# A change to a kernel

A Trainium2 kernel in raw Bass. Each change is traced through the code before it is run; then its result is given, and at the end why.

## The inputs

From the reference program:

~~~python
D_MODEL = 1024
BATCH = 1
SEQ = 512
DEPTH = 1
CTX_LEN = 256
GRID_W = 64
GDN_HEADS = 4
GDN_HEAD_DIM = 128
GDN_WIDTH = GDN_HEADS * GDN_HEAD_DIM
CONV_W = 5
CHUNK = 64
ROPE_BASE = 10000.0
NA_HEADS = 8
NA_HEAD_DIM = 64
NA_WIDTH = NA_HEADS * NA_HEAD_DIM
NA_ROWS = 8
NA_COLS = 16
MIX_WIDTH = GDN_WIDTH + NA_WIDTH
IN_COLS = 4 * GDN_WIDTH + 4 * GDN_HEADS + 3 * NA_WIDTH
N_EXPERTS = 16
CAPACITY_FACTOR = 2
D_EXPERT = 1024
EPS = 1e-6
DEPTH_2 = 2
N_META = 16
D_MIX = D_MODEL
D_POOL = D_MIX // 4
D_CONV = D_MIX // 4
D_RET = D_MIX - D_POOL - D_CONV
POOL_WINDOWS = (2, 4, 8, 16)
N_POOL_GROUPS = len(POOL_WINDOWS)
POOL_GROUP = D_POOL // N_POOL_GROUPS
CONV_WIDTH = 31
RET_HEADS = 4
RET_HEAD_DIM = D_RET // RET_HEADS
D_FF = ((8 * D_MODEL // 3 + 63) // 64) * 64
D_IN = D_POOL + 2 * D_CONV + 4 * D_RET
DEEPNORM_ALPHA = (2.0 * DEPTH_2) ** 0.25
DEEPNORM_BETA = (8.0 * DEPTH_2) ** -0.25
LN_EPS = 1e-5
_drawn_inputs = setup_inputs
def setup_inputs(seed=0):
    out = dict(first_inputs(seed))
    for name, value in second_inputs(seed + 1).items():
        if name != "x":
            out[name + "_2"] = value
    return out
def setup_inputs(seed=0):
    import zlib
    import numpy as np
    out = dict(_drawn_inputs(seed))
    spreads = {}
    factors = {'b_mod': 3.33,
     'norm_ffn': 2.715,
     'a_log': 3.447,
     'gdn_norm': 3.768,
     'na_rpb': 8.0,
     'pool_scale_2': 5.206,
     'conv_db_2': 8.0,
     'conv_ln_g_2': 6.159,
     'conv_ln_b_2': 8.0,
     'ret_gn_g_2': 5.336}
    for name, (base, spread) in spreads.items():
        noise = np.random.default_rng([zlib.crc32(name.encode()), seed]).standard_normal(out[name].shape)
        drawn = base * np.exp(spread * noise) if base else spread * noise
        out[name] = __import__('jax').numpy.asarray(drawn.astype(out[name].dtype))
    for name, factor in factors.items():
        out[name] = (out[name] * factor).astype(out[name].dtype)
    return out
~~~

## The kernel

This version passes the check below. Parts that the changes do not touch are left out, as marked.

~~~python
import numpy as np
import concourse.bass as bass
from concourse import mybir
from contextlib import ExitStack
F32 = mybir.dt.float32
F32R = mybir.dt.float32r
U32 = mybir.dt.uint32
ALU = mybir.AluOpType
ACT = mybir.ActivationFunctionType
AX = mybir.AxisListType
P = 128
D = 1024
# ... lines 13 to 32 left out
L = T + NMETA
LH = L // 2
DFF = 2752
FT = -(-DFF // P)
W13C = FT // 2
GROUPS = [(0, 7), (7, 7), (14, FT - 14)]
# ... lines 39 to 116 left out
    out, at = {}, 0
# ... lines 118 to 123 left out
        self.arena, self.at, self.end, self.base = arena, start, end, base
# ... lines 125 to 142 left out
        at = sorted(s.num for s in self.held)
# ... lines 144 to 156 left out
def build(nc, A, out):
    with ExitStack() as ctx:
        def sem(name):
            return ctx.enter_context(nc.semaphore(name))
        TOTAL = 53100
# ... lines 162 to 167 left out
        E = dict(nc=nc, A=A, out=out, sem=sem, arena=arena, PS=PS, slots=slots, arrived=arrived,
                 used=used, TOTAL=TOTAL, arena_at=arena_at,
                 low=nc.alloc_sbuf_tensor_at("low", [P, RING * SLOT], F32, offset=arena_at))
        HIGH = RING * SLOT
# ... lines 172 to 174 left out
        E["rows"] = nc.dram_tensor("mod_rows", (2, D), F32, kind="Internal").ap()
# ... lines 176 to 181 left out
    sem = PhaseSems(nc)
# ... lines 183 to 186 left out
    B.at = RING * SLOT + HT_AT
# ... lines 188 to 194 left out
    B.at = ht_at + DK * NT * P
# ... lines 196 to 411 left out
def attention(E, V):
    nc, A, arena, PS, slots = (E[k] for k in ("nc", "A", "arena", "PS", "slots"))
    sem = V["sem"]
# ... lines 415 to 479 left out
    def split_low(dve, n, m):
        dve.wait_ge(wh, CHT * (n - MODR) + m + 1)
        nc.vector.tensor_tensor(slice_of(w_lo(n), m), slice_of(slot_of(n), m), slice_of(w_hi, m).bitcast(F32), ALU.subtract).then_inc(wl, 1)
# ... lines 483 to 490 left out
    with nc.Block("na_project") as block:
# ... lines 492 to 599 left out
        def _(dve):
# ... lines 601 to 607 left out
            for k in LO_V:
                dve.wait_ge(h_sb, KORD.index(k) + 1)
                nc.vector.tensor_tensor(hg_lo[:, k, :], hg[:, k, :], hg_hi[:, k, :].bitcast(F32), ALU.subtract).then_inc(hl_v, 1)
# ... lines 611 to 613 left out
            for g in range(len(groups)):
# ... lines 615 to 618 left out
                if g == 2:
                    for half in range(2):
                        dve.wait_ge(ch_a, half + 1)
                        ks = slice(4 * half, 4 * half + 4)
                        nc.vector.tensor_tensor(hc_lo[:, ks, :], hc[:, ks, :], hc_hi[:, ks, :].bitcast(F32), ALU.subtract).then_inc(cl_v, 1)
                first, second = mod_step(g)
                if second is not None:
# ... lines 626 to 636 left out
                if first is not None:
# ... lines 638 to 643 left out
        def _(pool):
            for k in LO_P:
                pool.wait_ge(h_sb, KORD.index(k) + 1)
                nc.gpsimd.tensor_tensor(hg_lo[:, k, :], hg[:, k, :], hg_hi[:, k, :].bitcast(F32), ALU.subtract).then_inc(hl_p, 1)
# ... lines 648 to 677 left out
    sem = attend_sem
# ... lines 679 to 687 left out
    def values(a, t):
        if t < TCT:
            return nv[:, t, :]
        t -= TCT
        if 0 < a < 3:
            return nvs_b if a - 1 + t == 2 else nvs_a[:, a - 1 + t, :]
        return (nv[:, TCT + t, :], None, None, nv[:, TCT + 2 + t, :])[a]
    with nc.Block("na_attend") as block:
        @block.sync
        def _(sp):
            V["sem"].clear(sp)
# ... lines 699 to 710 left out
        def _(pe):
            for i in range(N + LAG + 1):
# ... lines 713 to 740 left out
                if 0 <= j < N:
# ... lines 742 to 751 left out
                    for t in range(TCT + 2):
                        for e in range(2):
                            h = 2 * hp + e
                            last = nc.tensor.matmul(PS[e * DN:(e + 1) * DN, 7, 0:P], values(a, t)[:, h * DN:(h + 1) * DN],
# ... lines 756 to 758 left out
        def _(dve):
            for i in range(N + LAG + 2):
# ... lines 761 to 778 left out
                if i == N + 1:
                    n = MODR + 3
                    dve.wait_ge(ah, 1)
                    nc.vector.tensor_tensor(slice_of(w_lo(n), 0), slice_of(slot_of(n), 0), slice_of(w_hi, 0).bitcast(F32), ALU.subtract).then_inc(al, 1)
# ... lines 783 to 827 left out
    V["sem"].release()
# ... lines 829 to 834 left out
def delta_rule(E, V):
    nc, A, arena, PS, slots = (E[k] for k in ("nc", "A", "arena", "PS", "slots"))
    sem = PhaseSems(nc)
# ... lines 838 to 865 left out
        sem(x) for x in ("tk_ps", "tk_sb", "sq_sb", "ss_sb", "nrm_ready", "nrm_sqrt", "tok_ready", "pad_zero"))
# ... lines 867 to 890 left out
    def split_low(dve, gi):
# ... lines 892 to 894 left out
        nc.vector.tensor_tensor(slice_of(w_lo(n), m), slice_of(slot_of(n), m), slice_of(w_hi, m).bitcast(F32), ALU.subtract).then_inc(gw, 1)
# ... lines 896 to 933 left out
    NS, NLEV_X = NLEV, NLEV - 1
# ... lines 935 to 944 left out
    (g_sb, k_sb, dm_sb, am_sb, x0_sb, de_sb, ae_sb, lt_sb, vn_sb, o_cp, l_sb, xt0_sb, a_sb, x_sb, xt_sb, at_sb, s_sb, o_add,
     ks_sb, qs_sb, r_sb, sg_sb) = ([sem(f"{x}{d}") for d in range(2)] for x in (
         "g_sb", "k_sb", "dm_sb", "am_sb", "x0_sb", "de_sb", "ae_sb", "lt_sb", "vn_sb", "o_cp", "l_sb", "xt0_sb", "a_sb",
# ... lines 948 to 956 left out
    def spread_decay(pool, s):
        for d in range(2):
# ... lines 959 to 961 left out
            nc.gpsimd.tensor_tensor(B[d]["GD"], spread(g[:, t, d * HG:d * HG + HG], P), over(C[STRICT_G[d]], HG),
                                    ALU.mult).then_inc(g_sb[d], 1)
# ... lines 964 to 999 left out
    def decay(pe, s):
        for d in range(2):
            if s >= 2:
                pe.wait_ge(ks_sb[d], s - 1)
            pe.wait_ge(g_sb[d], s + 1)
# ... lines 1005 to 1650 left out
def experts(E, V):
    nc, A, arena, PS, slots = (E[k] for k in ("nc", "A", "arena", "PS", "slots"))
    sem = PhaseSems(nc)
# ... lines 1654 to 1702 left out
        sem(x) for x in ("ht_ps", "ht_sb", "lg_ps", "lg_ready", "aff_e", "aff_done", "aft_ps", "aft_sb", "code_done",
                         "ct_ps", "code_zero"))
    def load_expert_chunk(sp, n, s):
        sp.dma_start(slots[s], A["wts"][bass.ds(W1N + RING * n + s, 1), :, :].rearrange("a p n -> (a p) n")).then_inc(arrived[s], 16)
    with nc.Block("route") as block:
# ... lines 1708 to 1733 left out
        def _(pool):
            for x in (2, 3):
                pool.wait_ge(oh_a, 5 + x)
                nc.gpsimd.tensor_tensor(out_part(out_lo[1], x), out_raw(1, x), out_part(out_hi[1], x).bitcast(F32), ALU.subtract).then_inc(ol_p, 1)
# ... lines 1738 to 1844 left out
        def _(dve):
# ... lines 1846 to 1866 left out
            def out_low(hf, x):
                dve.wait_ge(oh_a, 4 * hf + x + 1)
                nc.vector.tensor_tensor(out_part(out_lo[hf], x), out_raw(hf, x), out_part(out_hi[hf], x).bitcast(F32), ALU.subtract).then_inc(ol_v, 1)
            def tile_low(t):
                dve.wait_ge(yh_a, 2 - t)
                nc.vector.tensor_tensor(of_tile(y_lo, t), of_tile(yT, t), of_tile(y_hi, t).bitcast(F32), ALU.subtract).then_inc(yl_v, 1)
# ... lines 1873 to 1890 left out
            nc.vector.tensor_tensor(aff, lg, spread(m4, NE), ALU.subtract).then_inc(lg_ready, 1)
# ... lines 1892 to 1926 left out
    GATE, UP = [HI, LO], [LO, HI]
# ... lines 1928 to 1938 left out
    with nc.Block("experts") as block:
# ... lines 1940 to 2106 left out
        def _(dve):
# ... lines 2108 to 2133 left out
            def pair(i, last=False):
# ... lines 2135 to 2154 left out
                for half in range(2):
                    dve.wait_ge(yh_sb, 2 * i + (half + 1))
                    lo, hi = half * 512, (half + 1) * 512
                    nc.vector.tensor_tensor(ye_lo[:, lo:hi], ye[:, lo:hi], ye_hi[:, lo:hi].bitcast(F32), ALU.subtract).then_inc(yl_sb, 1)
# ... lines 2159 to 2192 left out
ITEM = D // 2
FROM = (0, 1, 0, 2, None, 3, 1)
SUMMED = {4: 1, 3: 2, 2: 3, 6: 4}
CSIZE, PIECES = [], []
eighth = 0
PAIR = 3 * P
PLAIN = 7
PAIR_ORDER = (0, 1, 3, 2, 5, 4, PLAIN, 6)
ITEM_AT, SET_WIDTH = [], []
def add_chunk(pieces):
    global eighth
    at = 0
    for n, room in pieces:
        if room in (7, 8):
            size = ITEM if room == 7 else PAIR
            ITEM_AT.append({})
            SET_WIDTH.append(size)
            for x in range(7) if room == 7 else PAIR_ORDER:
                ITEM_AT[-1][x] = len(PIECES)
                start, m = (4 * PAIR, 2 * P) if x == PLAIN else (size * (FROM[x] or 0), size)
                PIECES.append((len(CSIZE), at + start, m, eighth % 8, (len(ITEM_AT) - 1, x)))
                eighth += 1
        else:
            while eighth % 2 or eighth % 8 + abs(room) > 8 or (room < 0 and eighth % 8 != 6):
                eighth += 1
            PIECES.append((len(CSIZE), at, n, eighth % 8, None))
# ... lines 2219 to 2226 left out
for kind in ("ffn", "mixer", "ffn"):
    assert eighth % 8 == 0
    if kind == "ffn":
        for f0, nf in GROUPS:
# ... lines 2231 to 2242 left out
            add_chunk([BOTH])
        for _ in range(2):
            add_chunk([SINGLE] * 2)
NS = len(PIECES)
NSETS = len(ITEM_AT)
SETS = NSEVEN + 2 * NPAIR
S_FFN = 6 + 7 * NSEVEN + 1 + 2 * NPAIR * 8 + DK
S_MIX = S_FFN
# ... lines 2251 to 2257 stand in the diff
def second_block(E):
    nc, A, PS, arrived = (E[k] for k in ("nc", "A", "PS", "arrived"))
    HIGH = RING * SLOT
    low, high = E["low"], E["high"]
    slots = [low[:, s * SLOT2:(s + 1) * SLOT2] for s in range(RAW)]
    sem = E["sem"]
    o2, n2 = offsets(table2())
    B, tab, res, lnin = E["high_map"], E["tab2"], E["res"], E["lnin"]
# ... lines 2266 to 2271 left out
    B.at = -(-B.at // 8) * 8
# ... lines 2273 to 2277 left out
    B.at = -(-B.at // 8) * 8
    g_at = B.at
    GF = max(nf for _, nf in GROUPS)
    g_hi, g_lo = f32r("g_hi", g_at, GF, L), f32r("g_lo", g_at + GF * L, GF, L)
    GD = 6
# ... lines 2283 to 2294 left out
    key_sum = Map(low, s1_at, M2.at).take(ITEM)
    g_32 = Map(high, g_at + GF * L, E["TOTAL"], HIGH).take(GF, L)
# ... lines 2297 to 2311 left out
    def bank(b, h=None):
        return PS[:, b:b + 2, 0:LH] if h is None else PS[:, b + h, 0:LH]
# ... lines 2314 to 2317 left out
    def sums(b, fin):
        return PS[:, b, :] if fin else bank(b)
    def part(ap, h):
        return ap if h is None else ap[:, h * LH:(h + 1) * LH]
    class Sig:
        def __init__(self, name, per, first=0):
            self.sem, self.per, self.first = sem(name), per, first
        def wait(self, eng, l, n):
            eng.wait_ge(self.sem, n if l is None else l * self.per + (self.first + n))
    class LnSig:
        def __init__(self, name, per, first=None):
            self.per, self.sig = per, Sig(name, 3 * per, per if first is None else first)
            self.sem = self.sig.sem
        def wait(self, eng, l, uu, n):
            self.sig.wait(eng, l, n if l is None else uu * self.per + n)
# ... lines 2333 to 2338 left out
    FIRST_ORDER = ([("hi", 0, k, (0,)) for k in range(5)] + [("sums", 1), ("hi", 0, 5, (0,))] + [("hi", 0, k, (1,)) for k in range(6)] +
# ... lines 2340 to 2351 left out
    def halved(l, uu):
        return l is not None and not last_norm(l, uu)
    def summed(eng, l, uu, m, h=None):
        if l is None:
# ... lines 2356 to 2361 left out
    def centred(eng, l, uu, k, h=None):
        order = TO_CENTRE[None if l is None else halved(l, uu)]
# ... lines 2364 to 2367 left out
    def quads(b, at, x, first, last, mean="mean_d", js=range(4)):
# ... lines 2369 to 2388 left out
    def ln_half_pe(pe, l, uu, work):
        for kind, k, *h in [(*w, None)[:3] for w in work]:
# ... lines 2391 to 2399 left out
            elif kind == "rest":
                centred(pe, l, uu, k, h)
                last = quads(R_BANK, 256, res[:, k, :], k == 4, k == DK - 1, js=range(4) if h is None else (2 * h, 2 * h + 1))
                if k == DK - 1:
                    last.then_inc(ln_ep.sem, 1)
            elif kind == "square":
                ln_q.wait(pe, l, uu, SQUARED.index((k, h)) + 1)
                last = quads(S_BANK, 0, sqT[:, k, :], k == 0, k == DK - 1, js=range(4) if h is None else (2 * h, 2 * h + 1))
# ... lines 2408 to 2415 left out
    def ln_pe(pe, l, uu, at):
# ... lines 2417 to 2436 left out
        if at == "end" and l is None:
# ... lines 2438 to 2448 left out
    def ln_gain(l, uu):
        return lnin[:, 0:DK] if l is None else pr["ln_g"][:, uu * DK:(uu + 1) * DK]
    def ln_shift(l, uu):
        return lnin[:, DK:] if l is None else pr["ln_b"][:, uu * DK:(uu + 1) * DK]
    def params(eng, l, uu):
        if l is not None and uu == 0:
            par_in.wait(eng, l, 16)
    def ln_dve(dve, l, uu, evacuate):
        def minus(k):
            return nc.vector.tensor_tensor(halves(res[:, k, :]), halves(res[:, k, :]), bank(C_BANK), ALU.subtract)
# ... lines 2459 to 2461 left out
        def half_minus(h, k):
            x = part(res[:, k, :], h)
            nc.vector.tensor_tensor(x, x, PS[:, E_BANK[h], 0:LH], ALU.subtract)
# ... lines 2465 to 2467 left out
        def variance(h):
# ... lines 2469 to 2472 left out
            nc.vector.scalar_tensor_tensor(vq[r, :], PS[r, S_BANK, 0:QN], LN_EPS, dsq[r, :], ALU.add, ALU.subtract).then_inc(ln_e.sem, 1)
# ... lines 2474 to 2477 left out
        if l is None:
# ... lines 2479 to 2549 left out
    def ln_act(act, l, uu, split):
# ... lines 2551 to 2583 left out
        if l is None:
# ... lines 2585 to 2625 left out
    def ln_pool(pool, l, uu, split):
        if last_norm(l, uu):
            return
        def low(h, k):
            ln_f.wait(pool, l, uu, h * DK + k + 1)
            nc.gpsimd.tensor_tensor(part(h_lo[:, k, :], h), part(hT[:, k, :], h), part(h_hi[:, k, :], h).bitcast(F32),
                                    ALU.subtract).then_inc(ln_lp.sem, 1)
        if l is not None:
            split(0)
            split(1)
        for k in range(DK):
            if l is not None and k == 3:
                split(2)
            low(0, k)
        if l is not None:
# ... lines 2641 to 2647 left out
    w_h, w_lv, w_lp = Sig("w_h", NS), Sig("w_lv", sum(ON_VECTOR)), Sig("w_lp", NS - sum(ON_VECTOR))
# ... lines 2649 to 2651 left out
    def landed(eng, l, c):
        eng.wait_ge(arrived[c % RAW], 16 * (base + c // RAW + 1) if l is None else
                    l * (16 * LAYC // RAW) + 16 * (base + c // RAW + 1))
    def piece(i):
        c, at, n, e, x = PIECES[i % NS]
        s = slice(e * ITEM, e * ITEM + n)
        raw = key_sum[:, 0:n] if x and x[1] == 4 else slots[c % RAW][:, at:at + n]
        return c + (LAYC if i >= NS else 0), raw, w_hi[:, s], w_lo[:, s]
    def eighths(i):
        _, _, n, e, _ = PIECES[i % NS]
        return {x % 8 for x in range(e, e + -(-n // ITEM))}
    def split_act(act, l, i):
# ... lines 2664 to 2668 left out
        if occupant is not None and (l is not None or i > 3):
            product_done, n = last_product[occupant]
            product_done.wait(act, l, n)
        f, x = PIECES[i % NS][4] or (0, 0)
        if x in SUMMED:
            ws_sb.wait(act, l, 4 * f + SUMMED[x])
        nc.scalar.activation(hi, raw, ACT.Copy).then_inc(w_h.sem, 1)
    def split_pool(pool, l, i):
        if ON_VECTOR[i % NS]:
            return
        _, raw, hi, lo = piece(i)
        w_h.wait(pool, l, i + 1)
        if i % NS in LAST_DOWN:
            n, r = (GROUPS[-1][1] - 1) * P, slice(P // 2, P)
            nc.gpsimd.drain()
            nc.gpsimd.tensor_tensor(hi[r, n:], raw[r, n:], hi[r, n:].bitcast(F32), ALU.subtract)
            nc.gpsimd.drain()
            raw, hi, lo = raw[:, 0:n], hi[:, 0:n], lo[:, 0:n]
        nc.gpsimd.tensor_tensor(lo, raw, hi.bitcast(F32), ALU.subtract).then_inc(w_lp.sem, 1)
    def split_vector(dve, l, i):
        _, raw, hi, lo = piece(i)
        w_h.wait(dve, l, i + 1)
        nc.vector.tensor_tensor(lo, raw, hi.bitcast(F32), ALU.subtract).then_inc(w_lv.sem, 1)
    def low_done(eng, l, i):
        more, j = divmod(i, NS)
        w_l = w_lv if ON_VECTOR[j] else w_lp
        w_l.wait(eng, l, more * w_l.per + sum(x == ON_VECTOR[j] for x in ON_VECTOR[:j + 1]))
    def blocks_of(q):
        c, at, n = PIECES[ITEM_AT[q][0]][0:3]
        return c, n, [slots[c % RAW][:, at + n * x:at + n * (x + 1)] for x in range(4)]
    def weight_sum_1(dve, l, q):
        c, n, (a11, a12, a21, a22) = blocks_of(q)
        landed(dve, l, c)
        if q:
            low_done(dve, l, ITEM_AT[q - 1][4])
            ws_sb.wait(dve, l, 4 * q - 1)
        elif l:
            low_done(dve, l - 1, ITEM_AT[-1][4])
            ws_sb.wait(dve, l - 1, 4 * NSETS - 1)
        nc.vector.tensor_tensor(key_sum[:, 0:n], a21, a22, ALU.add).then_inc(ws_sb.sem, 1)
    def weight_sum_3(dve, l, q):
        c, n, (a11, a12, a21, a22) = blocks_of(q)
        ws_sb.wait(dve, l, 4 * q + 1)
        nc.vector.tensor_tensor(a21, a11, a21, ALU.subtract).then_inc(ws_sb.sem, 1)
    def weight_sum_2(dve, l, q):
        c, n, (a11, a12, a21, a22) = blocks_of(q)
        low_done(dve, l, ITEM_AT[q][0])
        ws_sb.wait(dve, l, 4 * q + 2)
        nc.vector.tensor_tensor(a11, key_sum[:, 0:n], a11, ALU.subtract).then_inc(ws_sb.sem, 1)
    def weight_sum_4(dve, l, q):
        c, n, (a11, a12, a21, a22) = blocks_of(q)
        low_done(dve, l, ITEM_AT[q][1])
        ws_sb.wait(dve, l, 4 * q + 3)
        nc.vector.tensor_tensor(a12, a12, a11, ALU.subtract).then_inc(ws_sb.sem, 1)
# ... lines 2723 to 2736 left out
    def first_three(pe, l, uu, i, fin=False):
# ... lines 2738 to 2745 left out
        for kind, h, *at in FIRST_ORDER:
# ... lines 2747 to 2762 left out
            elif late and kind == "sums":
# ... lines 2764 to 2767 left out
    UP = 7
    up_ps, sl_sb, g_sb, gh_sb, gl_sb = Sig("up_ps", 2 * UP), *(Sig(x, 2 * FT) for x in ("sl_sb", "g_sb", "gh_sb", "gl_sb"))
# ... lines 2770 to 2775 left out
    def tile_set(w, f):
        return w * SETS + f - F_SEVEN[0] + NPAIR * sum(f >= f0 + nf for f0, nf in GROUPS)
    def pair_set(w, g, p):
        return tile_set(w, sum(GROUPS[g]) - 1) + 1 + p
    PAIR_STEPS = [(0, 0), (0, 1)]
    PAIR_OUT = [(0, "x1")]
    for p in range(NPAIR):
        PAIR_STEPS += [(p, 3), (p, 2)] + [(p + 1, 0)] * (p + 1 < NPAIR) + [(p, 5), (p, 4)] + [(p + 1, 1)] * (p + 1 < NPAIR) + [(p, PLAIN), (p, 6)]
        PAIR_OUT += [(p, "y4"), (p, "x3")] + [(p + 1, "x1")] * (p + 1 < NPAIR) + [(p, x) for x in ("x5", "z", "y", "w", "x")]
    OUT_OF = {"x1": (0, 0, 0, 0), "z": (2, PLAIN, 0, 0), "x3": (0, 2, 1, 0), "y": (1, PLAIN, 1, 0), "y4": (1, 3, 1, 1), "x5": (0, 4, 1, 1),
              "w": (3, PLAIN, 1, 1), "x": (0, 6, 0, 1)}
# ... lines 2787 to 2789 left out
    t1_sb, t2_sb, t3_sb, t4_sb = (Sig(x, 4 * (GD // 2)) for x in ("t1_sb", "t2_sb", "t3_sb", "t4_sb"))
    t1h_sb, t3h_sb, t24h_sb = (Sig(x, 4 * (GD // 2)) for x in ("t1h_sb", "t3h_sb", "t24h_sb"))
    t1l_sb, t3l_sb, t24l_sb = (Sig(x, 4 * (GD // 2)) for x in ("t1l_sb", "t3l_sb", "t24l_sb"))
    def paired_group(g):
        return g < len(GROUPS) - 1
    def group_of(f):
        return next(g for g, (f0, nf) in enumerate(GROUPS) if f0 <= f < f0 + nf)
    def in_pairs(f):
        g = group_of(f)
        return paired_group(g) and f - GROUPS[g][0] < GD
    def sum_at(w, g, k):
        return (2 * w + g) * (GD // 2) + k
# ... lines 2802 to 2805 left out
    def pair_bank(g, p, b):
        return 4 * ((GROUPS[g][0] + GD - 1 + p) % 2) + b
# ... lines 2808 to 2821 left out
    def g_full(f, f0):
        return g_32[:, f - f0, :]
    def hidden_sums(dve, l, w, fin):
        ln_lp.wait(dve, l, 2 * w - 1, 2 * DK)
        h0, h1 = tokens_of(0, fin), tokens_of(1, fin)
        b11, b12, b21, b22 = hT[:, 0:4, h0], hT[:, 0:4, h1], hT[:, 4:8, h0], hT[:, 4:8, h1]
        nc.vector.tensor_tensor(b11, b12, b11, ALU.subtract).then_inc(ts_sb.sem, 1)
        nc.vector.drain()
        nc.vector.tensor_tensor(b12, b22, b12, ALU.subtract).then_inc(ts_sb.sem, 1)
        nc.vector.drain()
        nc.vector.tensor_tensor(b22, b22, b11, ALU.subtract).then_inc(ts_sb.sem, 1)
        nc.vector.drain()
        nc.vector.tensor_tensor(b21, b21, b22, ALU.subtract).then_inc(ts_sb.sem, 1)
# ... lines 2835 to 2845 left out
    def hidden_sums_low(dve, l, w, fin):
        for n, x in enumerate(SUM_ORDER):
# ... lines 2848 to 2850 left out
            for hi in sum_high(x, fin):
                m = hi.shape[1]
                last = nc.vector.tensor_tensor(t_lo[:, at:at + m, ts], hT[:, at:at + m, ts], hi.bitcast(F32), ALU.subtract)
                at += m
            last.then_inc(tl_sb.sem, 1)
    def seven_pe(pe, l, w, g, f0, f, fin):
        s, n = seventh(w, f), width(fin)
        x, y, z = (4 * (f % 2) + b for b in range(3))
        if f - f0 >= 2:
# ... lines 2860 to 2862 left out
            else:
                g_sb.wait(pe, l, w * FT + f - 1)
        else:
            pair_taken(pe, l, w, g - 1, 2 + f - f0, "x")
        for i, (b, of) in enumerate(((x, (0, 0)), (z, (4, 0)), (x, 2), (y, 3), (x, 1), (y, 4), (x, (4, 1)))):
# ... lines 2868 to 2871 left out
            wt = [v.rearrange("p (k n) -> p k n", n=P) for v in weights(pe, l, ITEM_AT[tile_set(w, f)][i])]
# ... lines 2873 to 2883 left out
    def pairs_pe(pe, l, w, g, fin):
        f0, nf = GROUPS[g]
        h0, h1, n = tokens_of(0, fin), tokens_of(1, fin), width(fin)
        def operands(x, k):
            if x == 0:
                return g_hi[:, k, h0], b_lo[:, k, h0]
            if x == 1:
                return g_hi[:, 3 + k, h0], b_lo[:, 3 + k, h0]
            if x == 6:
                return g_hi[:, 3 + k, h1], b_lo[:, 3 + k, h1]
            if x == 4:
                return g_hi[:, k, h1], g_lo[:, k, h0]
            if x == 3:
                return b_lo[:, k, h1], g_lo[:, k, h1]
            h = h1 if x == 2 else h0
# ... lines 2899 to 2903 left out
        for p, x in PAIR_STEPS:
            bank_x, bank_y, bank_z, bank_w = (pair_bank(g, p, b) for b in range(4))
            wt = [v.rearrange("p (k n) -> p k n", n=P) for v in weights(pe, l, ITEM_AT[pair_set(w, g, p)][x])]
# ... lines 2907 to 2914 left out
            elif p == 0 and x == 3:
                t3l_sb.wait(pe, l, sum_at(w, g, 2) + 1)
            elif p == 0 and x in (2, 5):
                t24l_sb.wait(pe, l, sum_at(w, g, 2) + 1)
            elif p == 0 and x == 4:
                t1l_sb.wait(pe, l, sum_at(w, g, 2) + 1)
# ... lines 2921 to 2926 left out
            elif x == PLAIN:
                if p == 0:
                    gl_sb.wait(pe, l, w * FT + f0 + nf)
                for b, m, h in ((bank_w, 1, h1), (bank_z, 0, h0), (bank_y, 1, h0)):
                    last = three(b, [v[:, m, :] for v in wt], (g_hi[:, GD, h], g_lo[:, GD, h]), b == bank_w, True)
                pair_taken(pe, l, w, g, p, "x5")
                last = three(bank_x, [v[:, 0, :] for v in wt], (g_hi[:, GD, h1], g_lo[:, GD, h1]), False, False)
            if x != PLAIN:
# ... lines 2935 to 2938 left out
    def ffn_pe(pe, l, w):
        i = w * S_FFN2
        fin = final(l, w)
        for g, (f0, nf) in enumerate(GROUPS):
            d0 = w * DN
            for f in range(f0, f0 + nf):
# ... lines 2945 to 2951 left out
                for z in range(2 if f < FT - 1 else 1):
# ... lines 2953 to 2955 left out
                    if f - f0 >= 2:
                        (g_sb if z else sl_sb).wait(pe, l, w * FT + f - 1)
# ... lines 2958 to 2969 left out
            for m, h in units:
# ... lines 2971 to 2978 left out
                for mm, f in [(m, f) for f in range(nf - paired)] + ([(0, nf - 1), (1, nf - 1)] if paired and m else []):
                    wm = held if mm == 0 else wt
                    if m == 0 and f == 0 and h is None:
# ... lines 2982 to 2985 left out
                    last = product(2 * (mm % apart), [x[:, f, :] for x in wm], (g_hi[:, f, :], g_lo[:, f, :]), f == 0, f == nf - 1, fin,
                                   range(2) if h is None else (h,), **(dict(pairs=STACKED) if f0 + f == FT - 1 else {}))
# ... lines 2988 to 2994 left out
    def ffn_act(act, l, w):
        i = w * S_FFN2
        fin = final(l, w)
        h0, h1 = tokens_of(0, fin), tokens_of(1, fin)
        down = [i + S_FFN - DK + m for m in range(DK)]
        def item(f, x):
            split_act(act, l, ITEM_AT[tile_set(w, f)][x])
        def pair_item(g, p, x):
            split_act(act, l, ITEM_AT[pair_set(w, g, p)][x])
        def gate_copy(f, f0):
            g_sb.wait(act, l, w * FT + f + 1)
            src = g_full(f, f0) if f < FT - 1 else gs[:, f % 2, :]
            ts = h0 if in_pairs(f) and f - f0 < 3 else slice(NMETA if fin else 0, L)
            nc.scalar.activation(g_hi[:, f - f0, ts], src[:, ts], ACT.Copy).then_inc(gh_sb.sem, 1)
        def first_sum_high(g, k):
            t1_sb.wait(act, l, sum_at(w, g, k) + 1)
            nc.scalar.activation(g_hi[:, k, h1], g_32[:, k, h0], ACT.Copy).then_inc(t1h_sb.sem, 1)
        def third_sum_high(g, k):
            t3_sb.wait(act, l, sum_at(w, g, k) + 1)
            nc.scalar.activation(b_lo[:, k, h1], g_32[:, k, h1], ACT.Copy).then_inc(t3h_sb.sem, 1)
        def other_sums_high(g, k):
            t2_sb.wait(act, l, sum_at(w, g, k) + 1)
            t4_sb.wait(act, l, sum_at(w, g, k) + 1)
            nc.scalar.activation(toks(t24_hi[k], fin), toks(g_32[:, 3 + k, :], fin), ACT.Copy).then_inc(t24h_sb.sem, 1)
# ... lines 3019 to 3027 left out
        def seven(g, f0, nf, f):
# ... lines 3029 to 3036 left out
            if before is not None and before < 3:
                after[5].append((first_sum_high, g, before))
            elif before is not None:
# ... lines 3040 to 3050 left out
            if f == F_SEVEN[0]:
                g_sb.wait(act, l, w * FT + f - 1)
# ... lines 3053 to 3056 left out
            if f == F_SEVEN[0]:
                g_sb.wait(act, l, w * FT + f)
            kept(f, 3, gs[:, 0, h0], 0)
# ... lines 3060 to 3063 left out
            kept(f, 5, gs[:, 0, h1], 0)
            c11_sb.wait(act, l, seventh(w, f) + 1)
            nc.scalar.activation(g_full(f, f0)[:, h0], g_full(f, f0)[:, h0], ACT.Silu)
# ... lines 3067 to 3077 left out
        for g, (f0, nf) in enumerate(GROUPS):
            for f in range(f0, f0 + nf):
# ... lines 3080 to 3095 left out
                if f >= 2:
                    g_sb.wait(act, l, n - 1)
                if f < FT - 1:
                    nc.scalar.activation(toks(gs[:, f % 2, :], fin), sums(4 * (f % 2), fin), ACT.Silu).then_inc(sl_sb.sem, 1)
                else:
                    nc.scalar.activation(toks(gs[64:128, f % 2, :], fin), sums(4, fin)[0:64], ACT.Silu).then_inc(sl_sb.sem, 1)
# ... lines 3102 to 3118 left out
                for p in range(1, NPAIR):
                    for x in PAIR_ORDER:
                        pair_item(g, p, x)
                for x in range(7):
                    item(f0 + nf, x)
            else:
                for x in range(3, DK):
                    split_act(act, l, down[x])
# ... lines 3127 to 3139 stand in the diff
            nc.gpsimd.tensor_tensor(g_lo[:, k, h0], g_32[:, k, h0], g_hi[:, k, h1].bitcast(F32), ALU.subtract).then_inc(t1l_sb.sem, 1)
        def third_sum_low(g, k):
            t3h_sb.wait(pool, l, sum_at(w, g, k) + 1)
            nc.gpsimd.tensor_tensor(g_lo[:, k, h1], g_32[:, k, h1], b_lo[:, k, h1].bitcast(F32), ALU.subtract).then_inc(t3l_sb.sem, 1)
        def other_sums_low(g, k):
            t24h_sb.wait(pool, l, sum_at(w, g, k) + 1)
            nc.gpsimd.tensor_tensor(toks(g_lo[:, 3 + k, :], fin), toks(g_32[:, 3 + k, :], fin), toks(t24_hi[k].bitcast(F32), fin),
                                    ALU.subtract).then_inc(t24l_sb.sem, 1)
        first = w * S_FFN2
        for i in range(first + 4, first + 6):
            split_pool(pool, l, i)
        for x in range(7):
            split_pool(pool, l, ITEM_AT[tile_set(w, F_SEVEN[0])][x])
        for g, (f0, nf) in enumerate(GROUPS):
            for f in range(max(f0, F_SEVEN[0]), min(f0 + nf, FT - 1)):
                last = f == f0 + nf - 1
                if f + 1 == FT - 1:
                    continue
                at = [i for i in sorted(ITEM_AT[pair_set(w, g, 0) if last else tile_set(w, f + 1)].values()) if not ON_VECTOR[i]]
                sums = paired_group(g) and f - 1 - f0 in range(3, GD)
# ... lines 3160 to 3180 stand in the diff
            split_pool(pool, l, i)
    def ffn_dve(dve, l, w):
        fin = final(l, w)
        h0, h1, wide = tokens_of(0, fin), tokens_of(1, fin), width(fin)
        def low_item(f, *xs):
            for x in xs:
                split_vector(dve, l, ITEM_AT[tile_set(w, f)][x])
        def pair_low(g, p, x):
            split_vector(dve, l, ITEM_AT[pair_set(w, g, p)][x])
        def gate_low(f, f0):
            gh_sb.wait(dve, l, w * FT + f + 1)
            j = f - f0
            src = g_full(f, f0) if f < FT - 1 else gs[:, f % 2, :]
            dst = b_lo[:, j, :] if in_pairs(f) else g_lo[:, j, :]
            ts = h0 if in_pairs(f) and j < 3 else slice(NMETA if fin else 0, L)
            nc.vector.tensor_tensor(dst[:, ts], src[:, ts], g_hi[:, j, ts].bitcast(F32), ALU.subtract).then_inc(gl_sb.sem, 1)
            if not in_pairs(f):
                return
            gl_sb.wait(dve, l, w * FT + f + 1)
            g = group_of(f)
# ... lines 3201 to 3208 stand in the diff
            nc.vector.tensor_tensor(toks(g_full(f, f0), fin), toks(g_full(f, f0), fin), toks(gs[:, 0, :], fin), ALU.mult).then_inc(g_sb.sem, 1)
        def seven(g, f0, nf, f):
            s = seventh(w, f)
            alone = f == f0 + nf - 1 or f + 1 not in F_SEVEN
            to_pairs = alone and paired_group(g)
            followed = f > f0 and f - 1 in F_SEVEN
            q = tile_set(w, f) + 1
            if not alone or to_pairs:
                weight_sum_1(dve, l, q)
            if followed:
                gated(f - 1, f0)
            elif f == F_SEVEN[0]:
                gate_low(f - 1, f0)
# ... lines 3222 to 3227 stand in the diff
            sv_sb.wait(dve, l, 4 * s + 1)
            nc.vector.tensor_tensor(g_full(f, f0)[:, h0], PS[:, 4 * (f % 2) + 2, 0:wide], gs[:, 1, 0:wide], ALU.add).then_inc(c11_sb.sem, 1)
            if followed:
# ... lines 3231 to 3237 stand in the diff
                low_item(f + 1, 3, 4)
            sv_sb.wait(dve, l, 4 * s + 4)
            nc.vector.tensor_tensor(gs[:, 0, h1], gs[:, 0, h1], gs[:, 1, LH:LH + wide], ALU.add)
            sv_ps.wait(dve, l, 7 * s + 6)
            nc.vector.tensor_tensor(gs[:, 0, h0], PS[:, 4 * (f % 2) + 1, 0:wide], gs[:, 0, h0], ALU.add).then_inc(c21_sb.sem, 1)
            if not alone:
                low_item(f + 1, 6)
# ... lines 3245 to 3250 stand in the diff
                if f in F_SEVEN:
                    seven(g, f0, nf, f)
                    continue
                if f == 0:
                    hidden_sums(dve, l, w, fin)
                    hidden_sums_low(dve, l, w, fin)
                    weight_sum_1(dve, l, tile_set(w, 3))
                    weight_sum_3(dve, l, tile_set(w, 3))
# ... lines 3259 to 3267 left out
                if f < FT - 1:
                    nc.vector.tensor_tensor(toks(g_full(f, f0), fin), toks(x, fin), sums(4 * (f % 2) + 2, fin), ALU.mult).then_inc(g_sb.sem, 1)
                else:
                    nc.vector.tensor_tensor(toks(x[0:64], fin), toks(x[64:128], fin), sums(4, fin)[64:128], ALU.mult)
                    nc.vector.drain()
                    nc.vector.tensor_tensor(toks(x[64:128], fin), toks(x[64:128], fin), sums(4, fin)[64:128], ALU.mult).then_inc(g_sb.sem, 1)
                if f != 2:
                    gate_low(f, f0)
            def pair_out(p, name):
# ... lines 3277 to 3284 left out
                x = res[:, 2 * p + m, (h0, h1)[h]]
                nc.vector.scalar_tensor_tensor(x, PS[:, pair_bank(g, p, b), 0:wide], 0.5, x, ALU.mult, ALU.add).then_inc(dv_sb.sem, 1)
            def evacuate(m, h=None):
                dn_ps.wait(dve, l, w * DN + (m if h is None else UNITS.index((m, h))) + 1)
                if h is not None:
                    x = part(res[:, m, :], h)
                    nc.vector.scalar_tensor_tensor(x, bank(2 * (m % 2), h), 0.5, x, ALU.mult, ALU.add).then_inc(dn_sb.sem, 1)
                    return
                nc.vector.scalar_tensor_tensor(toks(res[:, m, :], fin), sums(2 * (m % 2), fin), 0.5, toks(res[:, m, :], fin),
                                               ALU.mult, ALU.add).then_inc(dn_sb.sem, 1)
            if paired_group(g):
                f = f0 + nf
                pair_out(0, "x1")
                for p in range(NPAIR):
                    more = p + 1 < NPAIR
                    q = pair_set(w, g, p) + 1
                    weight_sum_1(dve, l, q)
                    pair_out(p, "y4")
                    pair_out(p, "x3")
# ... lines 3304 to 3319 stand in the diff
    units = ([("xp", t, "a") for t in range(2)] + [(k, t, e) for t in range(2) for k, e in (("ca", "v"), ("cg", "a"))] +
             [(k, t, "v") for t in range(RH) for k in "qk"] + [("v", t, "a") for t in range(10)] +
             [("g", 0, "a"), ("cm", 0, "v"), ("g", 1, "a"), ("cq", 0, "v"), ("g", 2, "a"), ("cb", 0, "v"), ("g", 3, "a")] +
             [("pw", t, "a") for t in range(2)] + [("pool", t, "a") for t in range(2)])
    place = {(kind, t): w for w, (kind, t, _) in enumerate(units)}
    double = [0, 1, 2, 3, 0, 3] + [1, 0] * 9 + [1, 0, 2, 3, 1, 0, 2, 3, 0, 1, 2]
    assert len(double) == len(units)
# ... lines 3327 to 3366 left out
    for w in range(2):
# ... lines 3368 to 3370 left out
        for g, (f0, nf) in enumerate(GROUPS):
# ... lines 3372 to 3380 left out
    def mix_pe(pe, l):
# ... lines 3382 to 3442 left out
        def values(h):
            st_sb.wait(pe, l, 4 * h + 4)
            if h:
                ro_sb.wait(pe, l, h)
                gq_sb.wait(pe, l, h)
            else:
                taken(pe, l, "pool", 1)
            vc_sb.wait(pe, l, 5 + 5 * (h // 2))
            for hf in range(2):
                lo, hi = hf * LH, (hf + 1) * LH
                parts = [i for i, s in enumerate(SEEN_AT) if s < hi]
                for i in parts:
                    a = max(SEEN_AT[i], lo)
                    c = KEY_COL[i] + a - SEEN_AT[i]
                    last = nc.tensor.matmul(PS[:, 4 + hf, a - lo:LH], v[:, i, h * P:(h + 1) * P], sT[h % 2][:, c:c + hi - a],
                                            start=(i == 0), stop=(i == parts[-1]))
            last.then_inc(ro_ps.sem, 1)
# ... lines 3460 to 3479 left out
        values(0)
        scores(2)
        taken(pe, l, "pw", 0)
        values(1)
# ... lines 3484 to 3486 left out
        values(2)
# ... lines 3488 to 3490 left out
        values(3)
# ... lines 3492 to 3507 left out
        for m, h in UNITS[2:]:
# ... lines 3509 to 3511 left out
            for k in range(DK):
                last = product(OUT_BANK[m], [x[:, part_of, k, :] for x in wt], (y_hi[:, k, :], y_lo[:, k, :]), k == 0, k == DK - 1, False,
                               range(2) if h is None else (h,))
# ... lines 3515 to 3593 left out
    def mix_pool(pool, l):
        nc.gpsimd.tensor_tensor(xp[:, 0, 0:16], C["cnt"][:, 0:16], C["cnt"][:, 0:16], ALU.subtract)
# ... lines 3596 to 3598 left out
        for i in range(4, 8):
            split_pool(pool, l, S_MIX + i)
        for i in range(8):
# ... lines 3602 to 3604 left out
            if i % 2:
                split_pool(pool, l, S_MIX + 8 + i // 2)
        for t in range(2):
# ... lines 3608 to 3610 left out
            for step in range(2 if t == 0 else 4):
                nc.gpsimd.tensor_tensor(dst[:, 2 * sh:], src[:, 2 * sh:], src[:, sh:544 - sh], ALU.add)
                nc.gpsimd.drain()
                src, sh, dst = dst, 2 * sh, (r if dst is s else s)
# ... lines 3615 to 3619 left out
            nc.gpsimd.tensor_tensor(yp[:, t, :], yp[:, t, :], x[:, 16:544], ALU.subtract)
            nc.gpsimd.drain().then_inc(yp_sb.sem, 1)
            split_pool(pool, l, S_MIX + 12 + t)
        def mixed_lo(k):
            yh_sb.wait(pool, l, k + 1)
            nc.gpsimd.tensor_tensor(y_lo[:, k, :], ymix[k], y_hi[:, k, :].bitcast(F32), ALU.subtract).then_inc(yl_p.sem, 1)
        split_pool(pool, l, S_OUT - 1)
        split_pool(pool, l, S_OUT)
        for k in range(4):
            mixed_lo(k)
        split_pool(pool, l, S_OUT + 1)
        for k in range(4, DK - 1):
            mixed_lo(k)
        for i in range(S_OUT + 2, S_FFN2):
            split_pool(pool, l, i)
    def mix_dve(dve, l):
# ... lines 3636 to 3681 left out
        for t in range(2):
            nc.vector.tensor_tensor(halves(acc[:, t, :]), halves(acc[:, t, :]), bank(b), ALU.subtract).then_inc(cc_sb.sem, 1)
# ... lines 3684 to 3735 left out
        nc.vector.tensor_tensor(y_lo[:, DK - 1, :], ymix[DK - 1], y_hi[:, DK - 1, :].bitcast(F32), ALU.subtract).then_inc(yl_v.sem, 1)
        def evacuate(m, h=None):
            wo_ps.wait(dve, l, UNITS.index((m, h)) + 1)
            ah_sb.wait(dve, l, DK + m + 1)
            if h is None:
# ... lines 3741 to 3753 left out
    with nc.Block("layers") as block:
        @block.sync
        def _(sp):
            for n in range(RAW, NL * LAYC):
                l0, c0 = divmod(n - RAW, LAYC)
                for v, w_l in ((True, w_lv), (False, w_lp)):
                    sp.wait_ge(w_l.sem, l0 * w_l.per + sum(p[0] <= c0 and x == v for p, x in zip(PIECES, ON_VECTOR)))
# ... lines 3761 to 3811 left out
        def _(pool):
            for z in range(4):
                split_pool(pool, None, z)
            ln_pool(pool, None, 0, None)
            for l in range(NL):
                ffn_pool(pool, l, 0)
                ln_pool(pool, l, 0, lambda z: split_pool(pool, l, S_MIX + z))
                mix_pool(pool, l)
                ln_pool(pool, l, 1, lambda z: split_pool(pool, l, S_FFN2 + z))
                ffn_pool(pool, l, 1)
                ln_pool(pool, l, 2, lambda z: split_pool(pool, l, NS + z))
# ... lines 3823 to 3849 left out
def lay_out_layers(f, w):
# ... lines 3851 to 3854 left out
    for l in range(NL):
        at = LAYC * l
        for kind, name in enumerate(("ffn1", "ffn2")):
# ... lines 3858 to 3867 left out
            for f0, nf in GROUPS:
# ... lines 3869 to 3890 left out
def lay_out_second(f, a):
    a["tab2"] = np.concatenate(list(table2().values()), 1)
# ... lines 3893 to 3907 left out
def lay_out(I):
# ... lines 3909 to 3922 left out
    a = {"wts": w, "wts2": w2, "wmod": mods[MODR:], "tab1": np.concatenate(list(table1().values()), 1)}
# ... lines 3924 to 3941 left out
        at = toe[:, :, NCOL * t:NCOL * (t + 1), KCOL[t]:KCOL[t] + KEYS // ROWS][:, rel]
# ... lines 3943 to 3965 left out
~~~

## The check

Each version is built for the chip and then run in the instruction-level simulator with its race detector on. The run must end, and the outputs must be finite and agree with the reference within bounds. A version can fail by a data race, a semaphore race, a deadlock, NaN or inf, wrong values, a read of memory that it has not written, or a refusal by the build. The simulator fills memory that was never written with NaN and refuses most reads of bytes that still belong to an earlier tile.

## Change 1, to the kernel above

~~~diff
--- before.py
+++ after.py
@@ -2251,7 +2251,7 @@
 S_FFN2 = NS - S_FFN
 assert eighth % 8 == 0
 assert len(CSIZE) == LAYC and LAYC % RAW == 0 and NSETS == 2 * SETS
-ON_VECTOR = [p[4] is not None and p[4][1] in ((1, *SUMMED) if SET_WIDTH[p[4][0]] == ITEM else (1, 2)) for p in PIECES]
+ON_VECTOR = [p[4] is not None and p[4][1] in ((1, *SUMMED) if SET_WIDTH[p[4][0]] == ITEM else range(PLAIN)) for p in PIECES]
 PARS, NPAR = offsets({k: np.zeros((1, n)) for k, n in [
     ("ln_g", 24), ("ln_b", 24), ("pool_scale", 2), ("conv_db", 2), ("conv_g", 2), ("conv_b", 2), ("gn", 4), ("dw", 2 * CW),
     ("pool_w", 2 * P), ("pw", 2 * 256)]})
@@ -3127,13 +3127,6 @@
     def ffn_pool(pool, l, w):
         fin = final(l, w)
         h0, h1 = tokens_of(0, fin), tokens_of(1, fin)
-        def third_sum(g, k):
-            g_sb.wait(pool, l, w * FT + GROUPS[g][0] + 3 + k + 1)
-            t1_sb.wait(pool, l, sum_at(w, g, k) + 1)
-            nc.gpsimd.tensor_tensor(g_32[:, k, h1], g_32[:, 3 + k, h1], g_32[:, k, h1], ALU.subtract).then_inc(t3_sb.sem, 1)
-        def fourth_sum(g, k):
-            t2_sb.wait(pool, l, sum_at(w, g, k) + 1)
-            nc.gpsimd.tensor_tensor(g_32[:, 3 + k, h0], g_32[:, 3 + k, h0], g_32[:, 3 + k, h1], ALU.subtract).then_inc(t4_sb.sem, 1)
         def first_sum_low(g, k):
             t2_sb.wait(pool, l, sum_at(w, g, k) + 1)
             t1h_sb.wait(pool, l, sum_at(w, g, k) + 1)
@@ -3160,21 +3153,15 @@
                 k = f - 4 - f0
                 split_pool(pool, l, at[0])
                 if sums:
-                    third_sum(g, k)
-                    fourth_sum(g, k)
-                for i in at[1:-3]:
-                    split_pool(pool, l, i)
-                if sums:
                     third_sum_low(g, k)
                     first_sum_low(g, k)
-                for i in at[max(1, len(at) - 3):]:
+                for i in at[1:]:
                     split_pool(pool, l, i)
                 if sums:
                     other_sums_low(g, k)
             if paired_group(g):
                 for p in range(1, NPAIR):
-                    for i in sorted(ITEM_AT[pair_set(w, g, p)].values()):
-                        split_pool(pool, l, i)
+                    split_pool(pool, l, ITEM_AT[pair_set(w, g, p)][PLAIN])
                 for x in range(7):
                     split_pool(pool, l, ITEM_AT[tile_set(w, f0 + nf)][x])
         for i in range(first + S_FFN - DK - 1, first + S_FFN):
@@ -3201,8 +3188,13 @@
             if j < 3:
                 nc.vector.tensor_tensor(g_32[:, j, h0], g_32[:, j, h1], g_32[:, j, h0], ALU.subtract).then_inc(t1_sb.sem, 1)
             else:
-                t3_sb.wait(dve, l, sum_at(w, g, j - 3) + 1)
+                n = sum_at(w, g, j - 3) + 1
+                t1_sb.wait(dve, l, n)
+                nc.vector.tensor_tensor(g_32[:, j - 3, h1], g_32[:, j, h1], g_32[:, j - 3, h1], ALU.subtract).then_inc(t3_sb.sem, 1)
+                t3_sb.wait(dve, l, n)
                 nc.vector.tensor_tensor(g_32[:, j, h1], g_32[:, j, h1], g_32[:, j - 3, h0], ALU.subtract).then_inc(t2_sb.sem, 1)
+                t2_sb.wait(dve, l, n)
+                nc.vector.tensor_tensor(g_32[:, j, h0], g_32[:, j, h0], g_32[:, j, h1], ALU.subtract).then_inc(t4_sb.sem, 1)
         def gated(f, f0):
             sl_sb.wait(dve, l, w * FT + f + 1)
             c21_sb.wait(dve, l, seventh(w, f) + 1)
@@ -3222,6 +3214,8 @@
                 low_item(f, 6)
             if not alone or to_pairs:
                 weight_sum_3(dve, l, q)
+                if to_pairs:
+                    pair_low(g, 0, 0)
                 split_vector(dve, l, ITEM_AT[q][1])
                 weight_sum_2(dve, l, q)
             sv_ps.wait(dve, l, 7 * s + 2)
@@ -3231,7 +3225,9 @@
                 gate_low(f - 1, f0)
             if to_pairs:
                 weight_sum_4(dve, l, q)
+                pair_low(g, 0, 3)
                 pair_low(g, 0, 2)
+                pair_low(g, 0, 5)
             elif not alone:
                 low_item(f + 1, 2)
                 weight_sum_4(dve, l, q)
@@ -3245,6 +3241,9 @@
             else:
                 gated(f, f0)
                 gate_low(f, f0)
+                if to_pairs:
+                    pair_low(g, 0, 4)
+                    pair_low(g, 0, 6)
         for g, (f0, nf) in enumerate(GROUPS):
             for f in range(f0, f0 + nf):
                 n = w * FT + f
@@ -3304,16 +3303,24 @@
                     weight_sum_3(dve, l, q)
                     if more:
                         pair_out(p + 1, "x1")
+                        pair_low(g, p + 1, 0)
                     split_vector(dve, l, ITEM_AT[q][1])
                     weight_sum_2(dve, l, q)
                     pair_out(p, "x5")
+                    if more:
+                        pair_low(g, p + 1, 3)
                     weight_sum_4(dve, l, q)
                     split_vector(dve, l, ITEM_AT[q][2])
                     for name in ("z", "y", "w"):
                         pair_out(p, name)
-                    if not more:
+                    if more:
+                        pair_low(g, p + 1, 5)
+                        pair_low(g, p + 1, 4)
+                    else:
                         low_item(f, 3)
                     pair_out(p, "x")
+                    if more:
+                        pair_low(g, p + 1, 6)
                 low_item(f, 4, 6)
             else:
                 ln_dve(dve, l, 2 * w, evacuate)
~~~

### Trace

1. The diff, hunk by hunk.
- `ON_VECTOR`: pair sets change from items (1, 2) to `range(PLAIN)`, that is 0 to 6. Touches which of `w_lv` / `w_lp` counts each item, and `Sig.per` for both.
- `ffn_pool`: `third_sum` and `fourth_sum` leave. Touches `g_32`, `t3_sb`, `t4_sb`.
- Pool loop: the `at[1:-3]` and `at[max(1, len(at) - 3):]` loops become one `at[1:]` loop; pairs p >= 1 split only `PLAIN`.
- `gate_low`: third, second and fourth sums on Vector, with self-waits on `t1_sb`, `t3_sb`, `t2_sb`.
- `seven`: `pair_low(g, 0, x)` for x = 0, 3, 5, 4, 6 is added around the existing 1 and 2.
- Pair loop of `ffn_dve`: `pair_low(g, p + 1, x)` for 0, 3, 5, 4, 6. Touches `w_lo`, `w_lv`, PSUM banks only through the neighbouring `pair_out`.

2. Are the counts of `w_lv` still in piece order? `low_done` waits for `sum(x == ON_VECTOR[j] for x in ON_VECTOR[:j + 1])`, so Vector must split in the order of `PIECES`. `PAIR_ORDER` is (0, 1, 3, 2, 5, 4, PLAIN, 6); without PLAIN it is 0, 1, 3, 2, 5, 4, 6. In `seven` with `to_pairs`: 0, then `split_vector(... [1])`, then 3, 2, 5, then 4, 6. In the pair loop: 0, `[1]`, 3, `[2]`, 5, 4, 6. Both match. When `more` is false the next set is a seven set: 1, 2, 3, then `low_item(f, 4, 6)`, unchanged. Order closes.

3. Pool order. For a tile set `at` = items 0 and 5, length 2: old `at[1:-3]` was empty and the last slice gave item 5, so the new loop is identical in order. For pair set 0 `at` = [PLAIN], split before `third_sum_low`. Does `w_h` for PLAIN depend on those lows? The ACT split of PLAIN may wait for a product eight pieces earlier, which is item 5's position in tile f's set, a product of `seven_pe`. That product uses `hT` sums, not `g_lo`. No cycle is visible there, though ACT's order in `seven` is left out. Then p = 1, 2, 3 PLAIN, then the next tile's 0 and 5: piece order.

4. The moved sums. Old `third_sum` waited for `g_sb` of j and `t1_sb`. On Vector, `gh_sb.wait(dve, l, w * FT + f + 1)` follows `gate_copy`, which itself waited for that `g_sb`. Then `t1_sb.wait` orders the first sum's read of `g_32[:, j-3, h1]` before the overwrite. The third sum reads `g_32[:, j, h1]` before the second overwrites it; `t3_sb.wait(dve, l, n)` sits between. `t2_sb.wait` sits before the fourth. ACT's read of tile j is over by `gh_sb`, and Vector's own by the `gl_sb` wait. The Trainium skill's VectorE page says DRAIN does not make a same-engine read-after-write safe, and here each has its semaphore. Operands are float32 in SBUF at the same start partition. `g_lo` shares its bytes with `g_32` (both at `g_at + GF * L`): `first_sum_low` waits for `t2_sb`, so the second sum has read `g_32[:, j-3, h0]`; `other_sums_low` waits for `t24h_sb`, behind t2 and t4. Closed.

5. Raw blocks. `weight_sum_2` overwrites a11 after `low_done(ITEM_AT[q][0])`: in `seven`, `pair_low(g, 0, 0)` precedes it. `weight_sum_4` overwrites a12 after item 1's low. The next `weight_sum_1` overwrites `key_sum` after item 4's low: `pair_low(g, 0, 4)` ends `seven` before the group loop's `weight_sum_1`, and `pair_low(g, p + 1, 4)` precedes the next trip's. Closed.

6. Vector's waits in `seven`. `pair_low(g, 0, 0)` waits for `w_h` of item 0, weaker than the wait of `split_vector(... [1])` right after. `pair_low(g, 0, 3)` is weaker than item 2's, which follows. `pair_low(g, 0, 5)` needs ACT's item 5 before Vector reaches `c21_sb`; ACT's placement is left out, so this stays undecided.

7. The pair loop, group 0, w = 0, l = 0, p = 0. `pair_set(0, 0, 0)` = `tile_set(0, 6) + 1` = 6 - 3 + 1 = 4 (with `F_SEVEN[0]` = 3, as `tile_set(w, 3)` being summed at f = 0 indicates). Sets 0 to 3 are seven sets with 5 Vector items each: 20. Pair set 4 gives 7: `w_lv` is 27 when the loop starts. `more` is true, since `res[:, 2 * p + m, ...]` over DK = 8 gives four pairs. q = 5. Vector issues: `weight_sum_1`, `pair_out(0, "y4")`, `pair_out(0, "x3")`, `weight_sum_3`, `pair_out(1, "x1")`, and only then `pair_low(g, 1, 0)`.

8. What does `pair_out(1, "x1")` need? `OUT_OF["x1"]` is (0, 0, 0, 0): bank x after step x = 0. `PAIR_STEPS` after the first two is (0,3), (0,2), (1,0), (0,5), (0,4), (1,1), (0,PLAIN), (0,6); `PAIR_OUT` is y4, x3, (1,"x1"), x5, z, y, w, x. The outputs line up with the steps' ends: y4 with 3, x3 with 2, (1,"x1") with (1,0). The wait line of `pair_out` is left out, but the read is `PS[:, pair_bank(g, p, b), 0:wide]` for p = 1, which only step (1, 0) fills with that result.

9. What does PE's step (1, 0) need? `weights(pe, l, ITEM_AT[pair_set(w, g, p)][x])` returns high and low parts. The low part of set 5's item 0 is now written only by `split_vector`, as `ON_VECTOR` is true and `split_pool` returns at once. Its `low_done` target is 20 + 7 + 1 = 28. The body of `weights` is left out; `low_done` is the printed gate for a low part.

10. Could another increment give the 28th? `w_lv.sem` is incremented only in `split_vector`, on Vector. Vector is strict FIFO and sits at `pair_out(1, "x1")` with the count at 27. PE runs (0,3) and (0,2), which Vector's y4 and x3 consume, then stops at (1, 0). Before the change item 0's low came from Pool, independent of Vector; the move closes a cycle: Vector waits for the product, PE waits for the low half, the low half stands behind Vector's wait.

11. Later places. `pair_low(g, p + 1, 3)` follows `pair_out(p, "x5")`, which needs only steps of p up to 4, all split earlier; 5, 4 and 6 of p + 1 likewise are needed only in the next trip. Item 1 of p + 1 is split before `x5`. Only item 0 is on the wrong side of its consumer.

12. Weighing. The cycle of steps 7 to 10 is met on every schedule in the first paired group, at p = 0. The ACT placement of step 6 would also be a hang if bad. No race or wrong operand turned up in the moved sums. The forecast is that the kernel stops with Vector and PE waiting on each other.

Verdict before the run: it deadlocks (chance of passing: 3 in 100).

### Result

The version deadlocked.

~~~text
DeadlockException: Deadlock detected!
simulate(): machine quiescent with 21 timeline(s) still parked — deadlock:
  core 0 I-10327: parked on SemWait { wait: SyncWait { sync_type: semaphore, id: 240, ant_name: Some("w_lv"), wait_mode: sem_ge_imm, wait_value: Some(28), wait_reg: None }, receive_overhead_ns: 12 }
  core 0 I-26966: parked on SemWait { wait: SyncWait { sync_type: semaphore, id: 238, ant_name: Some("ws_sb"), wait_mode: sem_ge_imm, wait_value: Some(23), wait_reg: None }, receive_overhead_ns: 8 }
  core 0 I-31870: parked on SemWait { wait: SyncWait { sync_type: semaphore, id: 241, ant_name: Some("w_h"), wait_mode: sem_ge_imm, wait_value: Some(49), wait_reg: None }, receive_overhead_ns: 35 }
[cut]
~~~

## Trying a fix

Steps 7 to 10 already found this cycle. The wait for `w_lv` 28 is the product wait of step 9. `ws_sb` 23 is 4 * 5 + 3, set 5's item 2 before `weight_sum_2`; `w_h` 49 is its `PLAIN`, piece 48. Item 0's low must precede `pair_out(p + 1, "x1")`.

~~~diff
--- before.py
+++ after.py
@@ -3303,6 +3303,6 @@
                     weight_sum_3(dve, l, q)
                     if more:
+                        pair_low(g, p + 1, 0)
                         pair_out(p + 1, "x1")
-                        pair_low(g, p + 1, 0)
                     split_vector(dve, l, ITEM_AT[q][1])
                     weight_sum_2(dve, l, q)
~~~

Item 0 of set p + 1 reuses the bytes of item 0 of set p, whose product is done, and its chunk landed before `weight_sum_1`; its high part therefore needs nothing behind Vector's new wait. Item 0 still precedes item 1, so the order of `w_lv` holds. Later `pair_low` calls follow products of set p that need no later split. The parked `w_h` 49 shows Pool past the first `seven`; left-out waits and later layers remain the risk. Chance of passing: 86 in 100.

The patched version passed the check.

The pass confirms that the swap breaks the cycle in the simulator; the patched version was not run on a chip. It cures the fault and keeps every item that the change moved. `pair_out(p + 1, "x1")` now stands behind item 0's split. Giving the `w_lv` wait to PE and the `w_h` wait to Pool rests on left-out lines. No other printed place needs mending.

## Why change 1 failed

The rule comes from the code: a queue may not wait for a product whose input it issues later. Before the change Pool split item 0, so its low half did not stand behind Vector's wait for the output. The VectorE queue is strict FIFO by the Trainium skill's tensor engine page, and its hang guide lists unsatisfiable semaphore waits as a cause, so a chip would hang too (not run).

The trace in hindsight. Steps 7 to 10 decided it, and the message agrees with their count. Step 11 is wrong in saying that `x5` needs only steps of p: `PAIR_STEPS` puts (p + 1, 0) before (p, 5) and (p, 4), so `x5` also stands behind item 0 of p + 1. Its conclusion that only item 0 is misplaced holds, since item 0's split is issued before `x5`.

Step 6 left ACT's place for item 5 open. Vector's reaching the pair loop, shown by the counts, and the pass of the patched version settle it. Step 3 left ACT's order in `seven` open, and it settles in the same way. Steps 8 and 9 rested on the unprinted wait in `pair_out` and body of `weights`; the message supports both. Step 7 inferred `F_SEVEN[0]` = 3 and four pairs. The trace named no second fault, and the run of the patched version showed none.

To carry over. When a piece of work moves from one engine's queue to another's, look in the new queue for earlier waits on a product that consumes that piece, or on one that stands behind such a product in its engine's queue; the increment must be issued before such a wait.
